# A change to a kernel

A Trainium2 kernel in raw Bass. Each change is traced through the code before it is run; then its result is given, and at the end why.

## The inputs

From the reference program:

~~~python
D_MODEL = 1024
BATCH = 1
SEQ = 1024
DEPTH = 1
PLE_DIM = 256
BLOCK = 128
EPS = 1e-6
ROPE_THETA = 10000.0
RET_HEADS = 4
RET_DK = 128
RET_DV = 128
RET_QKW = RET_HEADS * RET_DK
RET_VW = RET_HEADS * RET_DV
SGU_GROUPS = 4
SGU_GROUP_CH = 128
SGU_WIDTH = SGU_GROUPS * SGU_GROUP_CH
ATT_HEADS = 8
ATT_KV_HEADS = 2
ATT_DH = 64
ATT_GROUP = ATT_HEADS // ATT_KV_HEADS
ATT_QW = ATT_HEADS * ATT_DH
ATT_KVW = ATT_KV_HEADS * ATT_DH
WINDOW = 128
NEG_INF = -1e30
PEER_HEADS = 8
PEER_KEYS = 128
PEER_EXPERTS = PEER_KEYS * PEER_KEYS
PEER_QDIM = 256
PEER_TOPK = 16
IN_WIDTHS = (RET_QKW, RET_QKW, RET_VW, RET_VW,
             SGU_WIDTH, SGU_WIDTH,
             ATT_QW, ATT_KVW, ATT_KVW,
             D_MODEL, D_MODEL, D_MODEL)
D_IN = sum(IN_WIDTHS)
kernel_name = 'hybrid_retention_sgu_swa_peer_encoder'
_drawn_inputs = setup_inputs
def setup_inputs(seed: int = 0) -> dict:
    key = jax.random.key(seed)
    ks = jax.random.split(key, 26)
    nrm = lambda k, shp, sc: jax.random.normal(k, shp, jnp.float32) * sc
    gain = lambda k, shp: 1.0 + 0.05 * jax.random.normal(k, shp, jnp.float32)
    base_decay = jnp.log(2.0 ** (5.0 + jnp.arange(RET_HEADS, dtype=jnp.float32)) - 1.0)
    return {
        'x': nrm(ks[0], (BATCH, SEQ, D_MODEL), 1.0),
        'p': nrm(ks[1], (DEPTH, BATCH, SEQ, PLE_DIM), 1.0),
        'norm_mix': gain(ks[2], (DEPTH, D_MODEL)),
        'w_in': nrm(ks[3], (DEPTH, D_MODEL, D_IN), D_MODEL ** -0.5),
        'ret_decay': base_decay[None, None, :] + nrm(ks[4], (DEPTH, 2, RET_HEADS), 0.1),
        'ret_norm': gain(ks[5], (DEPTH, RET_VW)),
        'sgu_ln_g': gain(ks[6], (DEPTH, SGU_WIDTH)),
        'sgu_ln_b': nrm(ks[7], (DEPTH, SGU_WIDTH), 0.05),
        'sgu_w': nrm(ks[8], (DEPTH, SGU_GROUPS, BLOCK, BLOCK), BLOCK ** -0.5),
        'sgu_b': 1.0 + nrm(ks[9], (DEPTH, SGU_GROUPS, BLOCK), 0.1),
        'att_q_norm': gain(ks[10], (DEPTH, ATT_DH)),
        'att_k_norm': gain(ks[11], (DEPTH, ATT_DH)),
        'att_sink': nrm(ks[12], (DEPTH, ATT_HEADS), 0.5),
        'w_proj_ret': nrm(ks[13], (DEPTH, RET_VW, D_MODEL), RET_VW ** -0.5),
        'w_proj_sgu': nrm(ks[14], (DEPTH, SGU_WIDTH, D_MODEL), SGU_WIDTH ** -0.5),
        'w_proj_att': nrm(ks[15], (DEPTH, ATT_QW, D_MODEL), ATT_QW ** -0.5),
        'w_out': nrm(ks[16], (DEPTH, D_MODEL, D_MODEL), D_MODEL ** -0.5),
        'norm_ffn': gain(ks[17], (DEPTH, D_MODEL)),
        'peer_wq': nrm(ks[18], (DEPTH, D_MODEL, PEER_HEADS * PEER_QDIM), D_MODEL ** -0.5),
        'peer_keys': nrm(ks[19], (DEPTH, PEER_HEADS, 2, PEER_KEYS, PEER_QDIM // 2), (PEER_QDIM // 2) ** -0.5),
        'peer_u': nrm(ks[20], (DEPTH, PEER_EXPERTS, D_MODEL), D_MODEL ** -0.5),
        'peer_v': nrm(ks[21], (DEPTH, PEER_EXPERTS, D_MODEL), PEER_HEADS ** -0.5),
        'norm_ple': gain(ks[22], (DEPTH, D_MODEL)),
        'ple_gate': nrm(ks[23], (DEPTH, D_MODEL, D_MODEL), D_MODEL ** -0.5),
        'ple_proj': nrm(ks[24], (DEPTH, PLE_DIM, D_MODEL), PLE_DIM ** -0.5),
    }
def setup_inputs(seed=0):
    import zlib
    import numpy as np
    out = dict(_drawn_inputs(seed))
    spreads = {}
    factors = {'att_q_norm': 6.827, 'att_k_norm': 6.717, 'att_sink': 8.0, 'norm_ple': 6.931}
    for name, (base, spread) in spreads.items():
        noise = np.random.default_rng([zlib.crc32(name.encode()), seed]).standard_normal(out[name].shape)
        drawn = base * np.exp(spread * noise) if base else spread * noise
        out[name] = __import__('jax').numpy.asarray(drawn.astype(out[name].dtype))
    for name, factor in factors.items():
        out[name] = (out[name] * factor).astype(out[name].dtype)
    return out
~~~

## The kernel

This version passes the check below. Parts that the changes do not touch are left out, as marked.

~~~python
from contextlib import ExitStack
import numpy as np
import concourse.bass as bass
from concourse import mybir
from concourse.alu_op_type import AluOpType as ALU
F32 = mybir.dt.float32
BF16 = mybir.dt.bfloat16
U32 = mybir.dt.uint32
ACT = mybir.ActivationFunctionType
AX = mybir.AxisListType
P = 128
S, D = 1024, 1024
T = S // P
DC = D // P
assert DC == T
EPS = 1e-6
RH, RD = 4, 128
RW = RH * RD
G, GC = 4, 128
AH, AKV, AD = 8, 2, 64
AW, AKW = AH * AD, AKV * AD
WIN = 3 * P
NEG = -1e30
PH, PK, PC, TOPK = 8, 128, 128, 16
NSEL = PH * TOPK
CAND = TOPK * TOPK
PLE = 256
HB = 512
KEPT = 3
NR = 4 * (RD // 2)
NA = 2 * (AD // 2)
FIRST = 1
SLOTS = 11
class Semaphores:
    def __init__(self):
        self.taken = []
    def new(self, nc, name):
        self.taken.append((name, nc.alloc_semaphore(name)))
        return self.taken[-1][1]
    def prime(self, nc):
        for name, semaphore in self.taken:
            if not name.rstrip("0123456789").endswith(("_in", "_step")):
                nc.gpsimd.sem_inc(semaphore, FIRST)
        nc.all_engine_barrier()
    def clear(self, nc):
        nc.clear_and_free_semaphores([semaphore for _, semaphore in self.taken])
        nc.all_engine_barrier()
        self.taken = []
class Order:
    def __init__(self, eng, sem):
        self.eng, self.sem, self.n = eng, sem, 0
    def __call__(self, ins):
        ins.then_inc(self.sem, 1)
        self.n += 1
        self.eng.wait_ge(self.sem, self.n)
    def hold(self):
        self.eng.sem_inc(self.sem, 1)
        self.n += 1
    def turn(self):
        self.hold()
        self.eng.sem_clear(self.sem)
        self.n = 0
def ring(eng, ins, sem, value):
    ins.then_inc(sem, 1)
    eng.wait_ge(sem, value + FIRST)
def wide(ap, n):
    return ap.unsqueeze(2).to_broadcast([ap.shape[0], ap.shape[1], n])
def over(ap, n):
    return ap.unsqueeze(1).to_broadcast([ap.shape[0], n, ap.shape[1]])
def matmuls(pe, out, pairs):
    for n, (lhsT, rhs) in enumerate(pairs):
        last = pe.matmul(out, lhsT, rhs, start=(n == 0), stop=(n == len(pairs) - 1))
    return last
# ... lines 74 to 83 left out
class Decays:
    def __init__(self, A, R, sem, sb):
        K = 2 * RH
# ... lines 87 to 94 left out
    def load(self, sp):
        for dst, src in self.loads:
            sp.dma_start(dst[:], src).then_inc(self.Z["params_in"], 16)
    def loaded(self, eng):
        eng.wait_ge(self.Z["params_in"], 16 * len(self.loads))
    def scalar_part(self, act):
        Z = self.Z
# ... lines 102 to 134 left out
def keys_stage(nc, A, R, X):
    NW = 2 * RW + 2 * AKW
    with ExitStack() as ctx:
        sem = lambda n: R["semaphores"].new(nc, "k_" + n)
        sb = lambda n, s: ctx.enter_context(nc.sbuf_tensor("k_" + n, s, F32))
        pb = lambda n, s: ctx.enter_context(nc.psum_tensor("k_" + n, s, F32))
# ... lines 141 to 155 left out
        Z = {n: sem(n) for n in ("rms_ready square_ready xs_ready xt_done xnt_ready k_done v_done a_done pp_done pp_ready v_ready va_ready k_ready kt_done "
# ... lines 157 to 161 left out
        def tiles(eng, tile):
            with eng.Fori(0, T - 1) as t:
                tile(t, True)
            tile(T - 1, False)
# ... lines 166 to 200 left out
            def norm(t):
                act.wait_ge(x_in, t * 16 + 16)
                act.wait_ge(Z["xs_ready"], t + FIRST)
                ring(act, act.activation(junk[:], x[:], ACT.Square, accum_out=rms[:, 0:1]), Z["square_ready"], t + 1)
                ring(act, act.activation(rms[:, 1:2], rms[:, 0:1], ACT.Sqrt, scale=1.0 / D, bias=R["eps"][:]), Z["rms_ready"], t + 1)
# ... lines 206 to 240 left out
            def normed(t):
                dve.wait_ge(Z["rms_ready"], t + 1 + FIRST)
                step(dve.reciprocal(rstd[:], rms[:, 1:2]))
                dve.wait_ge(Z["xt_done"], t + FIRST)
                ring(dve, dve.tensor_scalar(xs[:], x[:], rstd[:, 0:1], None, ALU.mult), Z["xs_ready"], t + 1)
            def keep_transposed(t):
                dve.wait_ge(Z["xt_done"], t + 1 + FIRST)
                dve.wait_ge(Z["a_done"], t + FIRST)
                dve.wait_ge(xnt_out, t * 16 + FIRST)
                ring(dve, tt(xnt[:], p_xt[:].rearrange("p (c n) -> p c n", c=DC), wide(R["col_mix"][:], P), ALU.mult), Z["xnt_ready"], t + 1)
# ... lines 251 to 292 left out
            def transpose_input(t):
                pe.wait_ge(Z["xs_ready"], t + 1 + FIRST)
                pe.wait_ge(Z["pp_ready"], t + FIRST)
                for c in range(DC):
                    last = pe.transpose(p_xt[:, c * P:(c + 1) * P], xs[:, c * P:(c + 1) * P], R["ident"][:])
                last.then_inc(Z["xt_done"], 1)
# ... lines 299 to 344 left out
def branches_stage(nc, A, R, X):
    Q_A, Q_R, V_S, U_S, G_R = (n * HB for n in range(5))
    with ExitStack() as ctx:
        sem = lambda n: R["semaphores"].new(nc, "b_" + n)
        sb = lambda n, s: ctx.enter_context(nc.sbuf_tensor("b_" + n, s, F32))
        pb = lambda n: ctx.enter_context(nc.psum_tensor("b_" + n, [P, HB], F32))
# ... lines 351 to 375 left out
        Z = {n: sem(n) for n in names}
# ... lines 377 to 380 left out
        def tiles(eng, tile):
            tile(0, False)
            with eng.Fori(1, T) as t:
                tile(t, True)
# ... lines 385 to 398 left out
            def store(t):
                sp.wait_ge(Z["ya_t_ready"], t + 1 + FIRST)
                sp.wait_ge(Z["yr_t_ready"], t + 1 + FIRST)
                sp.wait_ge(Z["ys_t_ready"], t + 1 + FIRST)
                sp.dma_start(X["yt"][t], yt[:]).then_inc(yt_out, 16)
# ... lines 404 to 419 left out
            def cut(column, out, done):
                late = column // HB >= KEPT
                if late:
                    pe.wait_ge(w_in, 16)
                w = lambda c: w_last[:, c, column - KEPT * HB:column - KEPT * HB + HB] if late else R["w_branches"][:, c, column:column + HB]
                matmuls(pe, out[:], [(xnt[:, c, :], w(c)) for c in range(DC)]).then_inc(Z[done], 1)
            def transpose_outputs(t):
                pe.wait_ge(Z["yr_ready"], t + 1 + FIRST)
                tr(p4, ta).then_inc(Z["yr_t_done"], 1)
                pe.wait_ge(Z["ys_ready"], t + 1 + FIRST)
                tr(p2, ug).then_inc(Z["ys_t_done"], 1)
            def transpose_probs(t, heads):
                for n in heads:
                    pe.wait_ge(Z["exp_ready"], t * AH + n + 1 + FIRST)
                    if n >= 2:
                        pe.wait_ge(Z["pt_ready"], t * AH + n - 1 + FIRST)
                    for j in range(3):
                        last = pe.transpose((p7, p6)[n % 2][:, j * P:(j + 1) * P], sc[:, n, j * P:(j + 1) * P], R["ident"][:])
                    last.then_inc(Z["pt_done"], 1)
# ... lines 439 to 446 left out
            def transpose_attended(t):
                pe.wait_ge(Z["ya_ready"], t + 1 + FIRST)
                tr(p7, qsq).then_inc(Z["ya_t_done"], 1)
            def scores(t, heads):
                for n in heads:
                    c, half = n // 2, slice(AD * (n % 2), AD * (n % 2) + AD)
                    if n >= 2:
                        pe.wait_ge(Z["masked"], t * AH + n - 1 + FIRST)
                    pe.matmul((p0, p1)[n % 2][:, 0:WIN], qat[half, c * P:(c + 1) * P], win[half, :], start=True, stop=True).then_inc(Z["score_done"], 1)
# ... lines 456 to 481 left out
                    transpose_probs(t - 1, (6, 7))
                pe.wait_ge(Z["qr_ready"], t + 1 + FIRST)
                tr(p1, qr).then_inc(Z["qt_done"], 1)
                pe.wait_ge(Z["qa_ready"], t + 1 + FIRST)
                tr(p0, qa).then_inc(Z["qat_done"], 1)
                if before:
                    values(t - 1, (6, 7))
                pe.wait_ge(Z["qt_ready"], t + 1 + FIRST)
                pe.wait_ge(kt_in, t * 16 + 16)
                pe.wait_ge(Z["pt_ready"], t * AH + FIRST)
                for h in range(RH):
                    hs = slice(h * P, (h + 1) * P)
                    last = pe.matmul(p6[:, hs], kt[:, hs], qt[:, hs], start=True, stop=True)
                last.then_inc(Z["st_done"], 1)
                pe.wait_ge(Z["vn_ready"], t + 1 + FIRST)
                for g in range(G):
                    gs = slice(g * GC, (g + 1) * GC)
                    last = pe.matmul(p2[:, gs], w_mix[:, g, :], vg[:, gs], start=True, stop=True)
                last.then_inc(Z["mix_done"], 1)
                pe.wait_ge(Z["qat_ready"], t + 1 + FIRST)
                pe.wait_ge(Z["win_ready"], t + 1 + FIRST)
                scores(t, (0, 1))
                if before:
                    transpose_attended(t - 1)
                pe.wait_ge(Z["st_ready"], t + 1 + FIRST)
                pe.wait_ge(v_in, t * 16 + 16)
                for out, done, left, right in ((p5, "inner_done", st, lambda hs: v[:, hs]), (p6, "cross_b_done", qt, lambda hs: R["state_b"][:, t + 1, hs]),
                                               (p7, "cross_f_done", qt, lambda hs: R["state_f"][:, t, hs])):
                    if out is p6:
                        pe.wait_ge(Z["states_ready"], 1 + FIRST)
                    if out is p7:
                        pe.wait_ge(Z["ya_t_ready"], t + FIRST)
                    for h in range(RH):
                        hs = slice(h * P, (h + 1) * P)
                        last = pe.matmul(out[:, hs], left[:, hs], right(hs), start=True, stop=True)
                    last.then_inc(Z[done], 1)
                scores(t, range(2, AH))
            pe.wait_ge(par_in, 16 * len(par))
            tiles(pe, tile)
            transpose_outputs(T - 1)
            pe.wait_ge(Z["y_summed"], T + FIRST)
            transpose_probs(T - 1, (0, 1))
            for n in range(0, AH, 2):
                values(T - 1, (n, n + 1))
                if n + 2 < AH:
                    transpose_probs(T - 1, (n + 2, n + 3))
            transpose_attended(T - 1)
        @block.scalar
        def _(act):
            def exponentials(t):
                act.wait_ge(Z["max_ready"], t + 1 + FIRST)
                for n in range(AH):
                    ring(act, act.activation(sc[:, n, :], sc[:, n, :], ACT.Exp, bias=att[:, AH + n:AH + n + 1], scale=1.0,
                                             accum_out=att[:, 2 * AH + n:2 * AH + n + 1]), Z["exp_ready"], t * AH + n + 1)
                ring(act, act.activation(att[:, 3 * AH:4 * AH], att[:, 3 * AH:4 * AH], ACT.Exp), Z["sinks_ready"], t + 1)
                act.wait_ge(Z["ys_t_done"], t + 1 + FIRST)
                act.wait_ge(yt_out, t * 16 + FIRST)
                ring(act, act.copy(yt[:, RW:2 * RW], p2[:]), Z["ys_t_ready"], t + 1)
            def keep_attended(t):
                act.wait_ge(Z["ya_t_done"], t + 1 + FIRST)
                ring(act, act.copy(yt[:, 2 * RW:3 * RW], p7[:]), Z["ya_t_ready"], t + 1)
            def tile(t, before):
                to = lambda ins, name: ring(act, ins, Z[name], t + 1)
                if before:
                    exponentials(t - 1)
                    act.wait_ge(Z["ya_t_done"], t - 1 + FIRST)
                act.wait_ge(Z["qa_done"], t + 1 + FIRST)
                to(act.activation(qsq[:], p0[:], ACT.Square), "qsq_ready")
                act.wait_ge(Z["qss_ready"], t + 1 + FIRST)
                to(act.activation(small[:, 8:16], small[:, 0:8], ACT.Sqrt, scale=1.0 / AD, bias=R["eps"][:]), "qrms_ready")
                act.wait_ge(Z["score_done"], t * AH + FIRST)
                to(act.copy(win[:], R["ka_t"][:].rearrange("p t n -> p (t n)")[:, bass.ds(t * P, WIN)]), "win_ready")
                act.wait_ge(Z["vs_done"], t + 1 + FIRST)
                act.wait_ge(Z["mix_done"], t + FIRST)
                to(act.activation(vg[:], p2[:], ACT.Gelu), "vg_ready")
                act.wait_ge(Z["var_ready"], t + 1 + FIRST)
                to(act.activation(mv[:, 2:3], mv[:, 1:2], ACT.Sqrt, scale=1.0, bias=R["eps"][:]), "std_ready")
                act.wait_ge(Z["us_done"], t + 1 + FIRST)
                act.wait_ge(Z["ys_t_done"], t + FIRST)
                to(act.activation(ug[:], p3[:], ACT.Gelu), "ug_ready")
                act.wait_ge(Z["gr_done"], t + 1 + FIRST)
                act.wait_ge(Z["yr_ready"], t + FIRST)
                to(act.activation(silu[:], p4[:], ACT.Silu), "silu_ready")
                act.wait_ge(Z["qt_done"], t + 1 + FIRST)
                act.wait_ge(Z["cross_f_done"], t + FIRST)
                to(act.copy(qt[:], p1[:]), "qt_ready")
                act.wait_ge(Z["qat_done"], t + 1 + FIRST)
                to(act.copy(qat[:], p0[:]), "qat_ready")
                if before:
                    keep_attended(t - 1)
                act.wait_ge(Z["ss_ready"], t + 1 + FIRST)
                to(act.activation(small[:, 20:24], small[:, 16:20], ACT.Sqrt, scale=1.0 / RD, bias=R["eps"][:]), "rms_ready")
            tiles(act, tile)
            exponentials(T - 1)
            keep_attended(T - 1)
        @block.vector
        def _(dve):
            step = Order(dve, Z["dve_step"])
            hv = lambda ap: ap.rearrange("p (h d) -> p h d", h=RH)
            av = lambda ap: ap.rearrange("p (h d) -> p h d", h=AH)
            tt = dve.tensor_tensor
            def keep_retained(t):
                dve.wait_ge(Z["yr_t_done"], t + 1 + FIRST)
                dve.wait_ge(yt_out, t * 16 + FIRST)
                ring(dve, tt(hv(yt[:, 0:RW]), hv(p4[:]), wide(R["col_ret"][:], P), ALU.mult), Z["yr_t_ready"], t + 1)
            def keep_probs(t, heads):
                for n in heads:
                    dve.wait_ge(Z["pt_done"], t * AH + n + 1 + FIRST)
                    dve.wait_ge(Z["pv_done"], t * AH + max(n - 1, 0) + FIRST)
                    ring(dve, dve.tensor_copy(pt[:, n % 2, :], (p7, p6)[n % 2][:, 0:WIN]), Z["pt_ready"], t * AH + n + 1)
            def attended(t):
                dve.wait_ge(Z["sinks_ready"], t + 1 + FIRST)
                step(tt(att[:, 2 * AH:3 * AH], att[:, 2 * AH:3 * AH], att[:, 3 * AH:4 * AH], ALU.add))
                step(dve.reciprocal(att[:, 2 * AH:3 * AH], att[:, 2 * AH:3 * AH]))
                dve.wait_ge(Z["pv_done"], t * AH + AH + FIRST)
                ring(dve, tt(av(qsq[:]), av(p5[:]), wide(att[:, 2 * AH:3 * AH], AD), ALU.mult), Z["ya_ready"], t + 1)
            def masked(t, heads):
                for n in heads:
                    dve.wait_ge(Z["score_done"], t * AH + n + 1 + FIRST)
                    ring(dve, dve.scalar_tensor_tensor(out=sc[:, n, :], in0=(p0, p1)[n % 2][:, 0:WIN], scalar=AD ** -0.5, in1=mask[:],
                                                       op0=ALU.mult, op1=ALU.add), Z["masked"], t * AH + n + 1)
            def tile(t, before):
                step.turn()
                to = lambda ins, name: ring(dve, ins, Z[name], t + 1)
                if before:
                    keep_retained(t - 1)
                dve.wait_ge(Z["qsq_ready"], t + 1 + FIRST)
                to(dve.tensor_reduce(small[:, 0:8], av(qsq[:]), AX.X, ALU.add), "qss_ready")
                dve.wait_ge(Z["qrms_ready"], t + 1 + FIRST)
                step(dve.reciprocal(small[:, 8:16], small[:, 8:16]))
                dve.wait_ge(Z["qt_done"], t + FIRST)
                step(tt(av(qr[:]), av(p0[:]), wide(small[:, 8:16], AD), ALU.mult))
                step(tt(av(qr[:]), av(qr[:]), over(gain[:], AH), ALU.mult))
                dve.wait_ge(tab_in, t * 16 + 16)
                dve.wait_ge(Z["qat_done"], t + FIRST)
                rotate(step, dve, qa[:], qr[:], tab[:, NR:NR + AD // 2], tab[:, NR + AD // 2:NR + NA], (ta[:], tb[:]), AH, AD // 2,
                       lambda ins: to(ins, "qa_ready"))
                if before:
                    keep_probs(t - 1, (0, 1))
                dve.wait_ge(Z["qr_done"], t + 1 + FIRST)
                dve.wait_ge(Z["qt_done"], t + FIRST)
                rotate(step, dve, qr[:], p1[:], tab[:, 0:RD // 2], tab[:, RD // 2:RD], (ta[:], tb[:]), RH, RD // 2,
                       lambda ins: to(ins, "qr_ready"))
                if before:
                    keep_probs(t - 1, (2, 3))
                dve.wait_ge(Z["vg_ready"], t + 1 + FIRST)
                step(dve.bn_stats(bn[:], vg[:]))
                to(dve.bn_aggr(mv[:, 0:2], bn[:]), "var_ready")
                dve.wait_ge(Z["std_ready"], t + 1 + FIRST)
                step(dve.reciprocal(mv[:, 3:4], mv[:, 2:3]))
                step(dve.tensor_scalar(vg[:], vg[:], mv[:, 0:1], mv[:, 3:4], ALU.subtract, ALU.mult))
                step(tt(vg[:], vg[:], ln_g[:], ALU.mult))
                to(tt(vg[:], vg[:], ln_b[:], ALU.add), "vn_ready")
                if before:
                    keep_probs(t - 1, (4, 5))
                    keep_probs(t - 1, (6, 7))
                    attended(t - 1)
                dve.wait_ge(Z["st_done"], t + 1 + FIRST)
                dve.wait_ge(Z["inner_done"], t + FIRST)
                to(tt(st[:], p6[:], R["decay_mask"][:].rearrange("p h n -> p (h n)"), ALU.mult), "st_ready")
                dve.wait_ge(mask_in, t * 16 + 16)
                dve.wait_ge(Z["pt_done"], t * AH + FIRST)
                masked(t, (0, 1))
                dve.wait_ge(Z["cross_b_done"], t + 1 + FIRST)
                step(tt(hv(tb[:]), hv(p6[:]), wide(R["decays"][:, 24 + RH:24 + 2 * RH], RD), ALU.mult))
                dve.wait_ge(Z["cross_f_done"], t + 1 + FIRST)
                step(tt(hv(ta[:]), hv(p7[:]), wide(R["decays"][:, 16:16 + RH], RD), ALU.mult))
                step(tt(ta[:], ta[:], p5[:], ALU.add))
                to(tt(ta[:], ta[:], tb[:], ALU.add), "y_summed")
                masked(t, (2, 3))
                step(tt(tb[:], ta[:], ta[:], ALU.mult))
                to(dve.tensor_reduce(small[:, 16:20], hv(tb[:]), AX.X, ALU.add), "ss_ready")
                masked(t, (4, 5))
                dve.wait_ge(Z["mix_done"], t + 1 + FIRST)
                step(tt(hv(tb[:]), hv(p2[:]), wide(b_mix[:], GC), ALU.add))
                dve.wait_ge(Z["ug_ready"], t + 1 + FIRST)
                to(tt(ug[:], ug[:], tb[:], ALU.mult), "ys_ready")
                masked(t, (6, 7))
                step(dve.tensor_reduce(att[:, 0:AH], sc[:], AX.X, ALU.max))
                step(tt(att[:, 0:AH], att[:, 0:AH], R["sink"][:], ALU.max))
                step(tt(att[:, 3 * AH:4 * AH], R["sink"][:], att[:, 0:AH], ALU.subtract))
                to(dve.tensor_scalar(att[:, AH:2 * AH], att[:, 0:AH], -1.0, None, ALU.mult), "max_ready")
                dve.wait_ge(Z["rms_ready"], t + 1 + FIRST)
                step(dve.reciprocal(small[:, 20:24], small[:, 20:24]))
                dve.wait_ge(Z["silu_ready"], t + 1 + FIRST)
                step(tt(hv(tb[:]), hv(silu[:]), wide(small[:, 20:24], RD), ALU.mult))
                to(tt(ta[:], ta[:], tb[:], ALU.mult), "yr_ready")
            sb_ = lambda n: hv(R["state_b"][:, n, :])
            step(dve.memset(R["state_b"][:, T, :], 0.0))
            for t in range(T - 2, -1, -1):
                step(tt(hv(ta[:]), sb_(t + 2), wide(R["decays"][:, 32 + RH:32 + 2 * RH], RD), ALU.mult))
                last = tt(sb_(t + 1), sb_(t + 1), hv(ta[:]), ALU.add)
                if t:
                    step(last)
            ring(dve, last, Z["states_ready"], 1)
            dve.wait_ge(par_in, 16 * len(par))
            tiles(dve, tile)
            keep_retained(T - 1)
            keep_probs(T - 1, range(AH))
            attended(T - 1)
GROUPS = ((0, 1), (2, 3, 4), (5, 6, 7))
PAIRS = T * NSEL // 2
HEAD_PAIRS = TOPK // 2
RING = 4
CHUNK = 2048
UNITS = 6
DIAGS = 3
TENSOR_ROWS = 2 * ((1, 3, 5, 7),) + 3 * ((1, 3, 5, 6, 7),) + 3 * ((1, 2, 3, 5, 6, 7),)
ACCS = 3
PLE_TILES = ((0, 1), (2, 3, 4, 5, 6, 7))
PROLOGUE_US = 6.5
def on_tensor(r):
    return r % 8 in TENSOR_ROWS[r // NSEL]
class Job:
    def __init__(self, kind, us, at, n_pa, n_pb, chunk, n_chunks, g=None, i=None, n=None, half=None, j=None, y=None, t=None):
        self.kind, self.us, self.at, self.slot = kind, us, at, None
        self.n_pa, self.n_pb, self.chunk, self.n_chunks = n_pa, n_pb, chunk, n_chunks
        self.pa, self.pb = (), ()
        self.g, self.i, self.n, self.half, self.j, self.y, self.t = g, i, n, half, j, y, t
class Plan:
    def __init__(self):
        self.jobs, self.chunks, self.last_job = [], [], {}
        self.n_y = 0
        self.of = {}
        self.group(0)
        self.group(1)
        self.ple(PLE_TILES[0])
        self.group(2)
        self.ple(PLE_TILES[1])
        self.place()
        self.count()
        self.searches()
    def add(self, key, kind, us, pa=0, pb=0, chunk=None, n_chunks=0, **at):
        job = Job(kind, us, key, pa, pb, chunk, n_chunks, **at)
        self.jobs.append(job)
        self.of[(kind, *key)] = job
        return job
    def count(self):
        self.jobs.sort(key=lambda job: job.slot)
        self.at = [[] for _ in range(self.n_slots)]
        n_pa = n_pb = 0
        for job in self.jobs:
            job.pa, n_pa = tuple(range(n_pa, n_pa + job.n_pa)), n_pa + job.n_pa
            job.pb, n_pb = tuple(range(n_pb, n_pb + job.n_pb)), n_pb + job.n_pb
            for k in range(job.n_chunks):
                self.last_job[job.chunk + k] = job
            self.at[job.slot].append(job)
    def take(self, source, *indices):
        first = len(self.chunks)
        self.chunks += [(source, n) for n in indices]
        return first
    def group(self, g):
        tiles = GROUPS[g]
        k = len(tiles)
        for n in range(UNITS):
            c = self.take("w_late", 3 * n, 3 * n + 1)
            for i in range(k):
                self.add((g, n, i), "gate", 6.9, pa=1, chunk=c, n_chunks=2, g=g, n=n, i=i)
            c = self.take("w_late", 3 * n + 2)
            for i in range(k):
                self.add((g, n, i), "proj", 3.5, pb=1, chunk=c, n_chunks=1, g=g, n=n, i=i)
        for i in range(k):
            self.add((g, i), "turn", 1.8, pb=2, g=g, i=i)
        for half in range(2):
            c = self.take("w_late", 18 + 2 * half, 19 + 2 * half)
            for i in range(k):
                self.add((g, half, i), "out", 6.9, pb=1, chunk=c, n_chunks=2, g=g, half=half, i=i)
        for i in range(k):
            self.add((g, i), "xt", 1.8, pb=2, g=g, i=i)
        y0 = self.n_y
        for y in range(4 * k + 2):
            if y < 4 * k:
                j, i = divmod(y, k)
                if i == 0:
                    c = self.take("w_late", 22 + 2 * j, 23 + 2 * j)
                self.add((g, y), "query", 6.9, pa=1, chunk=c, n_chunks=2, g=g, i=i, j=j, y=y0 + y)
            if 1 <= y <= 4 * k:
                j, i = divmod(y - 1, k)
                self.add((g, y - 1), "qturn", 0.9, pb=1, g=g, i=i, j=j, y=y0 + y - 1)
            if y >= 2:
                j, i = divmod(y - 2, k)
                self.add((g, y - 2), "score", 0.9, pb=1, g=g, i=i, j=j, y=y0 + y - 2)
                self.of["scored", tiles[i], j] = self.jobs[-1]
        self.n_y += 4 * k
    def place(self):
        slot, used = 0, 0.0
        jobs = iter([job for job in self.jobs if job.t is None])
        start = self.of["score", 0, 1]
        for job in jobs:
            if used >= PROLOGUE_US or job.kind == "xt":
                slot, used = slot + 1, 0.0
            if job.kind == "xt":
                slot = max(slot, self.of["out", job.g, 1, job.i].slot + 3)
            job.slot = slot
            used += job.us
            if job is start:
                break
        self.first = slot + 2
        rest = list(jobs)
        us, at = 0.0, float(self.first)
        of_group = [sum(job.us for job in rest if job.g == g) for g in range(len(GROUPS))]
        rate = [PROLOGUE_US] + [0.0] * (len(GROUPS) - 1)
        begin = self.first + of_group[0] / PROLOGUE_US
        for g in range(1, len(GROUPS)):
            end = self.first + GROUPS[g][0] * NSEL // 2 - 2 * HEAD_PAIRS - 8
            rate[g] = of_group[g] / (end - begin)
            begin = self.first + len(PLE_TILES[0]) * NSEL // 2 + 6
        for job in rest:
            if job.g == 2:
                at = max(at, float(begin))
            if job.kind == "xt":
                at = max(at, self.of["out", job.g, 1, job.i].slot + 3.0)
            job.slot = int(at)
            at += job.us / rate[job.g]
        self.end = self.first + PAIRS
        self.n_slots = self.end + 10
        self.place_ple()
    def ple(self, tiles):
        c = self.take("w_late", 30, 31, 32, 33)
        for t in tiles:
            self.add((t,), "hturn", 1.8, pb=2, t=t)
            for half in range(2):
                self.add((t, half), "pgate", 6.9, pa=1, chunk=c + 2 * half, n_chunks=2, t=t, half=half)
    def place_ple(self):
        free = 0
        for t in range(T):
            queries = [job.slot for job in self.jobs if job.kind == "query" and job.g <= (t not in PLE_TILES[0]) + 1]
            slot = max(self.first + (t + 1) * NSEL // 2, max(queries) + 4, free)
            self.of["hturn", t].slot = slot + 1
            for half in range(2):
                self.of["pgate", t, half].slot = slot + 3 + half
            free = slot + 6
    def searches(self):
        self.order = [(t, h) for t in range(T) for h in range(PH)]
        self.parts, self.part_slot = [[] for _ in range(self.n_slots)], {}
        ready = lambda q: self.of["scored", self.order[q][0], self.order[q][1] // 2].slot + 1
        def put(slot, q, part):
            assert slot >= ready(q), (slot, q, ready(q))
            self.parts[slot].append((q, part))
            self.part_slot[q, part] = slot
        for q in range(2):
            for part, after in enumerate((-2, -2, -2, -1)):
                put(self.first + after + q, q, part)
        for q in range(2, T * PH):
            for part, after in enumerate((3, 4, 5, 7)):
                put(self.first + (q - 2) * HEAD_PAIRS + after, q, part)
def late_stage(nc, A, R, X):
    plan = Plan()
    with ExitStack() as ctx:
        sem = lambda n: R["semaphores"].new(nc, "l_" + n)
        sb = lambda n, s, d=F32: ctx.enter_context(nc.sbuf_tensor("l_" + n, s, d))
        psum = lambda n, s: ctx.enter_context(nc.psum_tensor("l_" + n, s, F32))
        K = max(len(g) for g in GROUPS)
        rows = sb("rows", [P, SLOTS, 2 * D])
        ring_rest = sb("ring", [P, RING - 2, CHUNK])
        xt = sb("xt", [P, K, D])
        yt = sb("yt", [P, 2 * K * RW])
        merged = sb("merged", [P, K, D])
        ht, o = sb("ht", [P, D]), sb("o", [P, D])
        xn, acc = sb("xn", [P, 2, D]), sb("acc", [P, ACCS, D])
        sgk = sb("sgk", [P, 2 * PH * PK])
        gain = sb("gain", [P, D])
        diag = [sb(f"diag{n}", [P, P]) for n in range(DIAGS)]
        s_in = sb("s_in", [P, 2, 2, PK])
        hot = sb("hot", [P, TOPK, 2, TOPK])
        top, top_at, top_f = sb("top", [P, 2, TOPK]), sb("top_at", [P, 2, TOPK], U32), sb("top_f", [P, 2, TOPK])
        best, best_at = sb("best", [P, 2, TOPK]), sb("best_at", [P, TOPK], U32)
        part_u, part_f = sb("part_u", [P, 2, TOPK], U32), sb("part_f", [P, 2, TOPK])
        soft, total = sb("soft", [P, 2, TOPK]), sb("total", [P, 2, 3])
        expert, gates = sb("expert", [P, 3, TOPK]), sb("gates", [P, 3, TOPK])
        at = sb("at", [P, 2, TOPK], U32)
        dots, wts = sb("dots", [P, TOPK]), sb("wts", [P, TOPK])
        rms, prms = sb("rms", [P, 3]), sb("prms", [P, 3])
        acc2 = psum("acc2", [P, D])
        pa = [psum(f"pa{n}", [P, HB]) for n in range(2)]
        pb = [psum(f"pb{n}", [P, HB]) for n in range(4)]
        sg = lambda i: sgk[:, i * HB:(i + 1) * HB]
        part_sum = sgk[:, K * HB:(K + 1) * HB]
        keys = sgk[:].rearrange("p (k n) -> p k n", n=PK)
        cand = hot[:].rearrange("p a k b -> p (a k b)")[:, 0:CAND]
        y_of = lambda br, i: yt[:, (br % 2 * K + i) * RW:(br % 2 * K + i + 1) * RW]
        mt = lambda i: yt[:, i * D:(i + 1) * D]
        q_of = lambda y: yt[:, (y % 2) * HB:(y % 2 + 1) * HB]
        qt_of = lambda y: yt[:, (2 + y % 2) * HB:(3 + y % 2) * HB]
        so_of = lambda y: yt[:, (4 + y % 2) * HB:(5 + y % 2) * HB]
        chunk = lambda n: R["ring"][:, n % RING, :] if n % RING < 2 else ring_rest[:, n % RING - 2, :]
        wide_chunk = lambda first, c: chunk(first + c // 4).rearrange("p (c n) -> p c n", c=4)[:, c % 4, :]
        nth = lambda g, i: sum(len(group) > i for group in GROUPS[:g + 1])
        n_dve = lambda r: sum(not on_tensor(n) for n in range(r))
        n_pe = lambda r: r - n_dve(r)
        ring_in = [sem(f"ring{n}_in") for n in range(RING)]
        xg_in, x_in = ([sem(f"{n}{i}_in") for i in range(K)] for n in ("xg", "x"))
        yt_in = [[sem(f"yt{n}_{i}_in") for i in range(K)] for n in range(2)]
        h_out, xn_out = [sem(f"h{i}_out") for i in range(K)], [sem(f"xn{i}_out") for i in range(K)]
        keys_in, gain_in = sem("keys_in"), sem("gain_in")
        s_out, scores_in = [sem(f"s{n}_out") for n in range(2)], [sem(f"scores{n}_in") for n in range(2)]
        xn_in, acc_in = [sem(f"xn{n}_in") for n in range(2)], [sem(f"acc{n}_in") for n in range(ACCS)]
        row_in = [sem(f"row{n}_in") for n in range(SLOTS)]
        pp_in, out_done = sem("pp_in"), sem("out_done")
        pa_done, pb_done = sem("pa_done"), sem("pb_done")
        pa_free, pb_free = [sem(f"pa{n}_free") for n in range(2)], [sem(f"pb{n}_free") for n in range(4)]
        (merged_done, rms_done, rms_ready, xs_ready, prms_done, prms_ready, prstd_ready, out_ready, dve_step, act_step,
         searched, best_ready, parts_ready, converted, neg_ready, exp_ready, sum_ready, gate_ready, chosen, at_ready,
         dot_done, act_done, wts_ready, diag_ready, acc_done, acc2_done, h2_ready, h2t_ready) = (sem(n) for n in (
             "merged_done rms_done rms_ready xs_ready prms_done prms_ready prstd_ready out_ready dve_step act_step "
             "searched best_ready parts_ready converted neg_ready exp_ready sum_ready gate_ready chosen at_ready "
             "dot_done act_done wts_ready diag_ready acc_done acc2_done h2_ready h2t_ready").split())
        block = ctx.enter_context(nc.Block())
        def wait(eng, semaphore, n):
            if n > 0:
                eng.wait_ge(semaphore, n)
        def freed_pa(eng, n):
            eng.wait_ge(pa_free[n % 2], n // 2 + 1)
        def freed_pb(eng, n):
            eng.wait_ge(pb_free[n % 4], n // 4 + 1)
        def loaded(eng, n):
            wait(eng, ring_in[n % RING], (n // RING + (n % RING >= 2)) * 16)
        def pair_of(s):
            g = s - plan.first
            return g if 0 <= g < PAIRS else None
        @block.sync
        def _(sp):
            def load_chunk(n):
                if n >= RING:
                    before = plan.last_job[n - RING]
                    if before.pa:
                        sp.wait_ge(pa_done, before.pa[-1] + 1)
                    else:
                        sp.wait_ge(pb_done, before.pb[-1] + 1)
                source, at = plan.chunks[n]
                sp.dma_start(chunk(n), A[source][at]).then_inc(ring_in[n % RING], 16)
            def load_group(g):
                if g:
                    k = len(GROUPS[g - 1])
                    sp.wait_ge(pa_done, plan.of["query", g - 1, 4 * k - 1].pa[0] + 1)
                for i, t in enumerate(GROUPS[g]):
                    sp.dma_start(xt[:, i, :], X["xnt"][t]).then_inc(xg_in[i], 16)
                if g:
                    score = plan.of["score", g - 1, 4 * k - 1]
                    sp.wait_ge(pb_done, score.pb[0] + 1)
                    for y in (score.y - 1, score.y):
                        sp.wait_ge(s_out[y % 2], (y // 2 + 1) * 16)
                for br in range(2):
                    load_branch(g, br)
            def load_branch(g, br):
                if br == 2:
                    sp.wait_ge(pb_done, plan.of["proj", g, 1, len(GROUPS[g]) - 1].pb[0] + 1)
                for i, t in enumerate(GROUPS[g]):
                    sp.dma_start(y_of(br, i), X["yt"][t][:, br * RW:(br + 1) * RW]).then_inc(yt_in[br % 2][i], 16)
            def load_x(g):
                for i, t in enumerate(GROUPS[g]):
                    sp.wait_ge(pb_done, plan.of["turn", g, i].pb[-1] + 1)
                    sp.dma_start(merged[:, i, :], A["x"][t]).then_inc(x_in[i], 16)
            def load_keys(g):
                sp.wait_ge(merged_done, sum(len(group) for group in GROUPS[:g + 1]))
                sp.dma_start(keys, A["peer_keys_t"]).then_inc(keys_in, 16)
            def store_normed(g, i):
                sp.wait_ge(xs_ready, sum(len(group) for group in GROUPS[:g]) + i + 1)
                sp.dma_start(X["xn"][GROUPS[g][i]], xt[:, i, :]).then_inc(xn_out[i], 16)
            def load_scores(q):
                t, h = plan.order[q]
                y = plan.of["scored", t, h // 2].y
                sp.wait_ge(s_out[y % 2], (y // 2 + 1) * 16)
                wait(sp, searched, q - 1)
                sp.dma_start(s_in[:, q % 2, :, :], X["s"][t][:, h * 2 * PK:(h + 1) * 2 * PK].rearrange("p (a b) -> p a b", a=2)).then_inc(scores_in[q % 2], 16)
            def load_xn(t):
                g = [n for n, group in enumerate(GROUPS) if t in group][0]
                i = GROUPS[g].index(t)
                sp.wait_ge(xn_out[i], nth(g, i) * 16)
                wait(sp, dot_done, (t - 1) * NSEL)
                sp.dma_start(xn[:, t % 2, :], X["xn"][t]).then_inc(xn_in[t % 2], 16)
            def load_h(t):
                g = [n for n, group in enumerate(GROUPS) if t in group][0]
                i = GROUPS[g].index(t)
                sp.wait_ge(h_out[i], nth(g, i) * 16)
                wait(sp, out_done, (t - ACCS + 1) * 16)
                sp.dma_start(acc[:, t % ACCS, :], X["h"][t]).then_inc(acc_in[t % ACCS], 16)
            def load_pp(t):
                sp.wait_ge(pa_done, plan.of["pgate", t, 1].pa[0] + 1)
                sp.dma_start(ht[:], X["pp"][t]).then_inc(pp_in, 16)
            def store_tile(t):
                sp.wait_ge(out_ready, t + 1)
                sp.dma_start(A["out"][t], acc[:, t % ACCS, :]).then_inc(out_done, 16)
            load_group(0)
            sp.dma_start(gain[:], A["norm_ffn"].partition_broadcast(P)).then_inc(gain_in, 16)
            for n in range(2, RING):
                load_chunk(n)
            chunks_at, scores_at, normed_at = ([[] for _ in range(plan.n_slots)] for _ in range(3))
# ... lines 970 to 976 left out
            for s in range(plan.n_slots):
                for g in range(len(GROUPS)):
                    if s == plan.of["proj", g, 1, len(GROUPS[g]) - 1].slot:
                        load_branch(g, 2)
                    if s == plan.of["turn", g, len(GROUPS[g]) - 1].slot:
                        load_x(g)
                        load_keys(g)
                    if g and s == plan.of["score", g - 1, 4 * len(GROUPS[g - 1]) - 1].slot:
                        load_group(g)
                for g, i in normed_at[s]:
# ... lines 987 to 1025 left out
        def _(pe):
            def into_pa(n):
                wait(pe, pa_free[n % 2], n // 2)
                return pa[n % 2]
            def into_pb(n):
                wait(pe, pb_free[n % 4], n // 4)
                return pb[n % 4]
            def turn8(job, x_c):
                for half in range(2):
                    out = into_pb(job.pb[half])
                    for c in range(4):
                        last = pe.transpose(out[:, c * P:(c + 1) * P], x_c(half * 4 + c), R["ident"][:])
                    last.then_inc(pb_done, 1)
            def gate(job):
                if job.i == 0:
                    loaded(pe, job.chunk)
                    loaded(pe, job.chunk + 1)
                if job.n == 0:
                    pe.wait_ge(xg_in[job.i], nth(job.g, job.i) * 16)
                matmuls(pe, into_pa(job.pa[0])[:], [(xt[:, job.i, c * P:(c + 1) * P], wide_chunk(job.chunk, c)) for c in range(DC)]).then_inc(pa_done, 1)
            def proj(job):
                if job.i == 0:
                    loaded(pe, job.chunk)
                br = job.n // 2
                pe.wait_ge(yt_in[br % 2][job.i], (nth(job.g, job.i) * (2 - br % 2) - (br == 0)) * 16)
                matmuls(pe, into_pb(job.pb[0])[:], [(y_of(br, job.i)[:, c * P:(c + 1) * P], wide_chunk(job.chunk, c)) for c in range(4)]).then_inc(pb_done, 1)
            def turn(job):
                pe.wait_ge(merged_done, sum(len(group) for group in GROUPS[:job.g]) + job.i + 1)
                turn8(job, lambda c: merged[:, job.i, c * P:(c + 1) * P])
            def out(job):
                if job.i == 0:
                    loaded(pe, job.chunk)
                    loaded(pe, job.chunk + 1)
                for n in plan.of["turn", job.g, job.i].pb:
                    freed_pb(pe, n)
                matmuls(pe, into_pb(job.pb[0])[:], [(mt(job.i)[:, c * P:(c + 1) * P], wide_chunk(job.chunk, c)) for c in range(DC)]).then_inc(pb_done, 1)
            def turn_normed(job):
                pe.wait_ge(xs_ready, sum(len(group) for group in GROUPS[:job.g]) + job.i + 1)
                turn8(job, lambda c: xt[:, job.i, c * P:(c + 1) * P])
            def query(job):
                if job.i == 0:
                    loaded(pe, job.chunk)
                    loaded(pe, job.chunk + 1)
                for n in plan.of["xt", job.g, job.i].pb:
                    freed_pb(pe, n)
                matmuls(pe, into_pa(job.pa[0])[:], [(xt[:, job.i, c * P:(c + 1) * P], wide_chunk(job.chunk, c)) for c in range(DC)]).then_inc(pa_done, 1)
            def turn_query(job):
                freed_pa(pe, query_of[job.y].pa[0])
                o = into_pb(job.pb[0])
                for c in range(4):
                    last = pe.transpose(o[:, c * P:(c + 1) * P], q_of(job.y)[:, c * P:(c + 1) * P], R["ident"][:])
                last.then_inc(pb_done, 1)
            def score(job):
                pe.wait_ge(keys_in, 16 * (job.g + 1))
                freed_pb(pe, qturn_of[job.y].pb[0])
                o = into_pb(job.pb[0])
                for c in range(4):
                    last = pe.matmul(o[:, c * P:(c + 1) * P], qt_of(job.y)[:, c * P:(c + 1) * P], keys[:, job.j * 4 + c, :], start=True, stop=True)
                last.then_inc(pb_done, 1)
            def turn_sum(job):
                pe.wait_ge(h2_ready, job.t + 1)
                turn8(job, lambda c: acc[:, job.t % ACCS, c * P:(c + 1) * P])
            def gate_product(job):
                loaded(pe, job.chunk)
                loaded(pe, job.chunk + 1)
                for n in plan.of["hturn", job.t].pb:
                    freed_pb(pe, n)
                matmuls(pe, into_pa(job.pa[0])[:], [(ht[:, c * P:(c + 1) * P], wide_chunk(job.chunk, c)) for c in range(DC)]).then_inc(pa_done, 1)
# ... lines 1094 to 1103 left out
            qturn_of = {job.y: job for job in plan.jobs if job.kind == "qturn"}
            programs = {"gate": gate, "proj": proj, "turn": turn, "out": out, "xt": turn_normed, "query": query, "qturn": turn_query, "score": score,
                        "hturn": turn_sum, "pgate": gate_product}
            for s in range(plan.n_slots):
# ... lines 1108 to 1115 left out
        def _(act):
            order = Order(act, act_step)
            def sigmoid_gate(job):
                act.wait_ge(pa_done, job.pa[0] + 1)
                if job.n:
                    freed_pb(act, plan.of["proj", job.g, job.n - 1, job.i].pb[0])
                act.activation(sg(job.i), pa[job.pa[0] % 2][:], ACT.Sigmoid).then_inc(pa_free[job.pa[0] % 2], 1)
            def keep_merged(job):
                for half in range(2):
                    n = job.pb[half]
                    act.wait_ge(pb_done, n + 1)
                    act.copy(mt(job.i)[:, half * HB:(half + 1) * HB], pb[n % 4][:]).then_inc(pb_free[n % 4], 1)
# ... lines 1128 to 1145 left out
            def keep_query(job):
                n = job.pa[0]
                act.wait_ge(pa_done, n + 1)
                if job.y > 1:
                    act.wait_ge(pb_done, qturn_of[job.y - 2].pb[0] + 1)
                act.copy(q_of(job.y), pa[n % 2][:]).then_inc(pa_free[n % 2], 1)
            def keep_turned(job):
                n = job.pb[0]
                act.wait_ge(pb_done, n + 1)
                act.copy(qt_of(job.y), pb[n % 4][:]).then_inc(pb_free[n % 4], 1)
            def keep_scores(job):
                n, y = job.pb[0], job.y
                act.wait_ge(pb_done, n + 1)
                wait(act, s_out[y % 2], y // 2 * 16)
                act.copy(so_of(y), pb[n % 4][:]).then_inc(pb_free[n % 4], 1)
                freed_pb(act, n)
                act.dma_start(X["s"][GROUPS[job.g][job.i]][:, job.j * HB:(job.j + 1) * HB], so_of(y)).then_inc(s_out[y % 2], 16)
# ... lines 1163 to 1181 left out
            def sigmoid_sum(job):
                n = job.pa[0]
                act.wait_ge(prstd_ready, job.t + 1)
                act.wait_ge(pa_done, n + 1)
                wait(act, out_ready, job.t)
                act.activation(o[:, job.half * HB:(job.half + 1) * HB], pa[n % 2][:], ACT.Sigmoid, scale=prms[:, 2:3]).then_inc(pa_free[n % 2], 1)
            def convert(q):
                act.wait_ge(parts_ready, q + 1)
                act.copy(part_f[:], part_u[:])
                act.mul(top_f[:, 0, :], top_at[:, 0, :], float(PK))
                act.copy(top_f[:, 1, :], top_at[:, 1, :]).then_inc(converted, 1)
            def exponentials(q):
                act.wait_ge(best_ready, q + 1)
                act.mul(total[:, q % 2, 0:1], best[:, q % 2, 0:1], -1.0).then_inc(neg_ready, 1)
                act.wait_ge(neg_ready, q + 1)
                act.activation(soft[:, q % 2, :], best[:, q % 2, :], ACT.Exp, bias=total[:, q % 2, 0:1], scale=1.0, accum_out=total[:, q % 2, 1:2]).then_inc(exp_ready, 1)
                act.wait_ge(exp_ready, q + 1)
            def share(q):
                act.wait_ge(sum_ready, q + 1)
                act.mul(gates[:, q % 3, :], soft[:, q % 2, :], total[:, q % 2, 2:3]).then_inc(gate_ready, 1)
                act.wait_ge(gate_ready, q + 1)
# ... lines 1203 to 1217 left out
            qturn_of = {job.y: job for job in plan.jobs if job.kind == "qturn"}
            programs = {"gate": sigmoid_gate, "turn": keep_merged, "xt": keep_normed, "query": keep_query, "qturn": keep_turned, "score": keep_scores,
                        "hturn": keep_sum, "pgate": sigmoid_sum}
            norms_at = [[] for _ in range(plan.n_slots)]
# ... lines 1222 to 1248 left out
            def evacuate(n, ins):
                ins.then_inc(pb_free[n % 4], 1)
                freed_pb(dve, n)
# ... lines 1252 to 1268 left out
            def add_input(job):
                n = job.pb[0]
                dve.wait_ge(pb_done, n + 1)
                dve.wait_ge(x_in[job.i], nth(job.g, job.i) * 16)
                m = merged[:, job.i, job.half * HB:(job.half + 1) * HB]
                evacuate(n, tt(m, pb[n % 4][:], m, ALU.add))
            def scale(g, i):
                k = sum(len(group) for group in GROUPS[:g]) + i
                dve.wait_ge(rms_ready, k + 1)
                order(dve.reciprocal(rms[:, 2:3], rms[:, 1:2]))
                dve.wait_ge(gain_in, 16)
                dve.scalar_tensor_tensor(out=xt[:, i, :], in0=merged[:, i, :], scalar=rms[:, 2:3], in1=gain[:], op0=ALU.mult, op1=ALU.mult).then_inc(xs_ready, 1)
                dve.wait_ge(xs_ready, k + 1)
            def reciprocal_rms(job):
                dve.wait_ge(prms_ready, job.t + 1)
                if job.t:
                    freed_pa(dve, plan.of["pgate", job.t - 1, 1].pa[0])
                dve.reciprocal(prms[:, 2:3], prms[:, 1:2]).then_inc(prstd_ready, 1)
                dve.wait_ge(prstd_ready, job.t + 1)
            def output(t):
                for half in range(2):
                    freed_pa(dve, plan.of["pgate", t, half].pa[0])
                dve.wait_ge(pp_in, (t + 1) * 16)
                order(tt(o[:], o[:], ht[:], ALU.mult))
                tt(acc[:, t % ACCS, :], acc[:, t % ACCS, :], o[:], ALU.add).then_inc(out_ready, 1)
                dve.wait_ge(out_ready, t + 1)
            def top16(scores, values, where):
                for k in range(2):
                    eight = slice(8 * k, 8 * k + 8)
                    order(dve.max(values[:, eight], scores))
                    order(dve.max_index(where[:, eight], values[:, eight], scores))
                    if k == 0:
                        order(dve.match_replace(out=scores, in_to_replace=values[:, eight], in_values=scores, imm_value=-3e38))
            def search_keys(q, half):
                dve.wait_ge(scores_in[q % 2], (q // 2 + 1) * 16)
                wait(dve, converted, q)
                top16(s_in[:, q % 2, half, :], top[:, half, :], top_at[:, half, :])
# ... lines 1306 to 1342 left out
            def finish(t):
                dve.wait_ge(acc_done, n_dve((t + 1) * NSEL))
                dve.wait_ge(acc2_done, n_pe((t + 1) * NSEL))
                tt(acc[:, t % ACCS, :], acc[:, t % ACCS, :], acc2[:], ALU.add).then_inc(h2_ready, 1)
                dve.wait_ge(h2_ready, t + 1)
# ... lines 1348 to 1377 left out
SPILLS = {"xnt": [T, P, DC * P], "v": [T, P, RW], "kt": [T, P, RW], "yt": [T, P, 3 * RW], "pp": [T, P, D], "h": [T, P, D], "xn": [T, P, D],
          "s": [T, P, 2 * PH * PK]}
def build_program(nc, A, X=None):
    if X is None:
        X = {n: nc.dram_tensor(f"kept_{n}", s, F32).ap() for n, s in SPILLS.items()}
    with ExitStack() as ctx:
        R = {"semaphores": Semaphores()}
        for n, s, d in (("ident", [P, P], F32), ("eps", [P, 1], F32), ("col_ple", [P, DC], F32), ("iota16", [P, TOPK], F32)):
            R[n] = ctx.enter_context(nc.sbuf_tensor("all_" + n, s, d))
        R["ring"] = ctx.enter_context(nc.sbuf_tensor("all_ring", [P, 2, CHUNK], F32))
        with ExitStack() as mixers:
            for n, s in (("col_mix", [P, DC]), ("col_ret", [P, RH]), ("sink", [P, AH]), ("decays", [P, 40]), ("decay_mask", [P, RH, P]), ("state_f", [P, T + 1, RW]), ("state_b", [P, T + 1, RW]), ("ka_t", [P, T + 2, P]), ("va", [P, T + 2, AKW]),
                         ("w_branches", [P, DC, KEPT * HB])):
                R[n] = mixers.enter_context(nc.sbuf_tensor("mix_" + n, s, F32))
# ... lines 1392 to 1396 left out
def constants():
    def rotary(dim):
        inv = (np.float32(1.0) / (np.float32(10000.0) ** (np.arange(0, dim, 2, dtype=np.float32) / np.float32(dim)))).astype(np.float32)
        ang = np.arange(S, dtype=np.float32)[:, None] * inv[None, :]
        return np.cos(ang).astype(np.float32), np.sin(ang).astype(np.float32)
# ... lines 1402 to 1414 left out
    return {"rotary": table, "window_mask": mask, "distance": distance, "exponent_col": exponents, "ident": np.eye(P, dtype=np.float32),
            "iota16": np.tile(np.arange(TOPK, dtype=np.float32), (P, 1))}
# ... lines 1417 to 1428 left out
    def quarters(w):
        w = np.asarray(w).reshape(-1, 4, P, HB).transpose(0, 2, 1, 3)
        return [part.reshape(P, CHUNK) for part in w]
# ... lines 1432 to 1456 left out
def kernel(**inputs):
# ... lines 1458 to 1461 left out
    A = {n: nc.dram_tensor(f"in_{n}", a.shape, mybir.dt.from_np(a.dtype), kind="ExternalInput").ap() for n, a in arrays.items()}
    A["out"] = nc.dram_tensor("out", (T, P, D), F32, kind="ExternalOutput").ap()
# ... lines 1464 to 1467 left out
~~~

## The check

Each version is built for the chip and then run in the instruction-level simulator with its race detector on. The run must end, and the outputs must be finite and agree with the reference within bounds. A version can fail by a data race, a semaphore race, a deadlock, NaN or inf, wrong values, a read of memory that it has not written, or a refusal by the build. The simulator fills memory that was never written with NaN and refuses most reads of bytes that still belong to an earlier tile.

## Change 1, to the kernel above

~~~diff
--- before.py
+++ after.py
@@ -679,14 +679,14 @@
             keep_retained(T - 1)
             keep_probs(T - 1, range(AH))
             attended(T - 1)
-GROUPS = ((0, 1), (2, 3, 4), (5, 6, 7))
+GROUPS = ((0, 1, 2), (3, 4), (5, 6, 7))
 PAIRS = T * NSEL // 2
 HEAD_PAIRS = TOPK // 2
 RING = 4
 CHUNK = 2048
 UNITS = 6
 DIAGS = 3
-TENSOR_ROWS = 2 * ((1, 3, 5, 7),) + 3 * ((1, 3, 5, 6, 7),) + 3 * ((1, 2, 3, 5, 6, 7),)
+TENSOR_ROWS = 5 * ((1, 3, 5, 6, 7),) + 3 * ((1, 2, 3, 5, 6, 7),)
 ACCS = 3
 PLE_TILES = ((0, 1), (2, 3, 4, 5, 6, 7))
 PROLOGUE_US = 6.5
@@ -766,7 +766,7 @@
     def place(self):
         slot, used = 0, 0.0
         jobs = iter([job for job in self.jobs if job.t is None])
-        start = self.of["score", 0, 1]
+        start = self.of["score", 0, 2]
         for job in jobs:
             if used >= PROLOGUE_US or job.kind == "xt":
                 slot, used = slot + 1, 0.0
~~~

### Trace

1. The diff, in order.
 - `GROUPS` becomes `((0, 1, 2), (3, 4), (5, 6, 7))`. It drives the job slots, the chunk list, `xt`/`merged`/`yt` use, `nth` and the `xg_in`/`x_in`/`yt_in` counts.
 - `TENSOR_ROWS` gives tile 2 onward the same five-of-eight row split that tile 2 already had, and tiles 0 and 1 gain row 6. It feeds `n_pe`/`n_dve`.
 - `start` becomes `("score", 0, 2)`, which moves `first`.

2. `TENSOR_ROWS`: 5 + 3 = 8 entries, so `r // NSEL` from 0 to 7 is in range. `n_dve` and `n_pe` both derive from `on_tensor`, so the counts in `finish` follow. `dot` and `weigh` are partly left out. Nothing printed conflicts.

3. Buffers: `K` was 3 and is still 3, so there is no SBUF growth. `nth(2, 2)` = 2 (groups 0 and 2), which matches two loads into `xg_in[2]`. For `yt_in`, br 0 gives nth*2-1 and br 2 gives nth*2, agreeing with two loads per group on index 0. These counts close.

4. Do the first searches meet `assert slot >= ready(q)`? With k = 3 the prologue runs to score 2. Score 0 follows query 2 and score 2 follows query 4; each 6.9 us query fills a slot, so score 0 lies at least one slot before `start`. `put` at `first - 2` = the start slot is therefore legal. For q = 2, y = 3 is one set (8.7 us at 6.5) later, about `first`+1, against `first`+3. Closed.

5. Rates, counting slots from `first`. After score 2, group 0 has 7 queries, 8 qturns and 9 scores: 48.3 + 7.2 + 8.1 = 63.6 us, so `begin` = 9.8. Group 1: `end` = 3*64 - 16 - 8 = 168; its work is 82.8 + 42 + 3.6 + 27.6 + 3.6 + 55.2 + 7.2 + 7.2 = 229.2 us, rate 1.449. Its jobs fill 9.8 to 168. Tile 3 is searched from 22*8 + 3 = 179, so the assert holds.
 Group 2: `begin` = 2*64 + 6 = 134 and `end` = 320 - 24 = 296. Its work is 343.8 us, rate 2.12. Yet `at = max(at, float(begin))` leaves `at` at 168, since group 1 ends after 134. The group therefore runs from about 168 to 330. Score (2,0) falls at 168 + 261.9/2.12 = 291, before 307, so the assert still holds.

6. Where do the PLE jobs land? For t = 0, 1, `place_ple` takes queries with `job.g <= 1`. The last query of group 1 starts 11.4 us before its end: 168 - 7.9 = slot 160. For t = 0: slot 164, hturn 165, pgates 167 and 168, `free` = 170. For t = 1: hturn 171, pgates 173 and 174.

7. Is the ring compatible with that order? `self.ple(PLE_TILES[0])` takes its four chunks c..c+3 before `self.group(2)`, whose first gate takes c+4 and c+5. With `RING = 4`, `load_chunk(c+4)` waits on `plan.last_job[c]`. `count` walks sorted jobs, so that is pgate (1, 0), slot 173: `sp.wait_ge(pa_done, before.pa[-1] + 1)`.
 Gate (2, 0, 0) is at slot 167 or 168, before 173. PE takes jobs by slot (part of that loop is left out, but `pa` numbers follow the same sort). In it, `loaded(pe, job.chunk)` waits for `ring_in` of c+4. That increment needs `pa_done` beyond pgate (1, 0), which PE would issue later. Every `pa_done` increment comes from PE's own matmuls, in numbered order. PE waits on SP, and SP on PE: a cycle.

8. Did the old grouping avoid it? Group 1 ended near 104, pgates for t = 1 sat at about 131 and 132, and group 2 began at 134. The order held there, and is inverted here.

9. A second place: tiles 2 upward wait for group 2's queries. The last starts at 168 + 332.4/2.12 = 324, so hturn (2) is at 329. `load_h(5)` waits for `out_done` 48, the output of tile 2, whereas tile 5's rows begin near slot 320. With `ACCS = 3` that makes a further likely cycle; `weigh` is left out, so it is not relied on.

10. Weighing: no assertion or size fault appears in the printed code, and both groups 0 and 1 appear to proceed. Chunk c+4 depends on a PE job placed after its own consumer, regardless of timing. `chunks_at` is left out, but no SP placement can remove the printed semaphore waits. The forecast is a hang when PE reaches the first gate of group 2.

Verdict before the run: it deadlocks (chance of passing: 4 in 100).

### Result

The version deadlocked.

~~~text
DeadlockException: Deadlock detected!
simulate(): machine quiescent with 7 timeline(s) still parked — deadlock:
  Core 0: PE waits for SP, SP waits for PE.
  The program has branches, so an instruction said to be still to come may never run.
  Core 0: PE is stuck at I-8693 (EventSemaphore, just before kernel.py:72): l_ring0_in (Sem100) is 240 and must be >= 256. SP I-2290 (DMACopy, kernel.py:912) would add 16, but comes 6 instructions after I-2280, where SP is stuck; 8 more instructions would add to it.
  Core 0: SP is stuck at I-2280 (DMACopy, kernel.py:961): l_pa_done (Sem146) is 51 and must be >= 53. PE I-8702 (Matmult, kernel.py:72) would add 1, but comes 9 instructions after I-8693, where PE is stuck; 44 more instructions would add to it.
  Core 0: ACT is stuck at I-13310 (Activation, kernel.py:1122): l_pa_done (Sem146) is 51 and must be >= 52. PE I-8702 (Matmult, kernel.py:72) would add 1, but comes 9 instructions after I-8693, where PE is stuck; 44 more instructions would add to it.
  Core 0: DVE is stuck at I-20376 (EventSemaphore, just before kernel.py:1341): l_wts_ready (Sem176) is 126 and must be >= 127. ACT I-13321 (Activation, kernel.py:1211) would add 1, but comes 8 instructions after I-13310, where ACT is stuck; 209 more instructions would add to it.
  Core 0: PL is stuck at I-3981 (RegisterMove, just before kernel.py:1019): l_acc2_done (Sem179) is 208 and must be >= 209. PE I-8705 (Matmult, kernel.py:1101) would add 1, but comes 11 instructions after I-8693, where PE is stuck; 479 more instructions would add to it.
~~~

## Trying a fix

Step 7 found it. PE waits for `l_ring0_in` 256, chunk 64 of gate (2, 0, 0); SP stands in `load_pp(0)` for `l_pa_done` 53, pgate (0, 1), numbered after that gate. The fault is group 1's late `end`; ending before `PLE_TILES[0]` finishes restores the order.

~~~diff
--- before.py
+++ after.py
@@ -784,5 +784,5 @@
         begin = self.first + of_group[0] / PROLOGUE_US
         for g in range(1, len(GROUPS)):
-            end = self.first + GROUPS[g][0] * NSEL // 2 - 2 * HEAD_PAIRS - 8
+            end = self.first + (len(PLE_TILES[0]), GROUPS[g][0])[g - 1] * NSEL // 2 - 2 * HEAD_PAIRS - 8
             rate[g] = of_group[g] / (end - begin)
             begin = self.first + len(PLE_TILES[0]) * NSEL // 2 + 6
~~~

Counted from `first`, group 1 now runs from 9.8 to 104 at rate 2.43. The pgates of tile 1 then fall at 131 and 132, before group 2 begins at 134, and group 2 ends near 296. Tile 2's output again precedes tile 5's rows at 320, which also answers step 9. The main risk is a left-out placement or wait that dislikes a three-two-three grouping; the printed counts and search assertions still close. Chance of passing: 86 in 100.

The patched version passed the check.

The run confirms that the earlier `end` clears the deadlock. It does not test the forecast's slot numbers one by one, and the patched version was not run on a chip. The patch cures the fault and keeps every line of the change. It gives up group 1's spread over slots 104 to 168. `place` still takes group 2's `begin` from a fixed formula; an assert there against `place_ple`'s slots would guard the next regrouping.

## Why change 1 failed

The rule is the ring's own. A chunk is loaded only after `plan.last_job` of the chunk `RING` places earlier, so PE must be given that job before the first consumer of the new chunk. No wait enforces that order; the slots alone do. Before the change group 1's deadline of 104 lay ahead of `begin`, 134, and kept it. The circular wait does not depend on timing. A chip would hang too.

The trace in hindsight. The forecast of a hang was right, and step 7 decided it. Its open "167 or 168" for gate (2, 0, 0) is settled as 167, since the `pa` numbering puts the gate between the two pgates of tile 0. SP stopped earlier than step 7's wait, in `load_pp(0)`; the wait on pgate (1, 0) stands behind it.

Step 1 is false in "gives tile 2 onward the same five-of-eight row split": of tile 2 onward, only tiles 2 to 4 have five rows, and tiles 5 to 7 keep six.

Step 9's second cycle was never reached in the failing run. In the patched version group 2 ends near 296, so tile 2's hturn is near 295 and its pgates near 298, before 320. That version passed with the new `TENSOR_ROWS` and `start` in place, so neither line was a fault. Steps 2, 7, 9 and 10 touched left-out lines. Of these only step 7's inference bears on the verdict, PE's job order from the `pa` numbering, and the message bears that order out.

To carry over. When a change regroups jobs in a slot-planned kernel with a ring of chunks, compare the order in which chunks are taken with the order of their consumers by slot. A later chunk's consumer placed before the last user of the chunk it replaces, on the same engine, is a deadlock.
